# A change to a kernel

A Trainium2 kernel in Tile for eight cores. Each change is traced through the code before it is run; then its result is given, and at the end why.

## The inputs

From the reference program:

~~~python
D_MODEL = 1024
BATCH = 1
SEQ = 512
DEPTH = 4
N_MIXERS = 3
N_A_LAYERS = (DEPTH + 2) // 3
N_B_LAYERS = (DEPTH + 1) // 3
N_C_LAYERS = DEPTH // 3
NORM_EPS = 1e-6
NEG_BIG = -1e30
LB_FLOOR = 1e-30
A_WIDTH = D_MODEL
A_HEAD_DIM = 128
A_HEADS = A_WIDTH // A_HEAD_DIM
A_CHUNK = 64
B_HEAD_DIM = 64
B_HEADS = D_MODEL // B_HEAD_DIM
B_WIDTH = B_HEADS * B_HEAD_DIM
DILATED_GROUPS = ((128, 1), (512, 4), (2048, 16))
B_N_GROUPS = len(DILATED_GROUPS)
ALIBI_MAX_EXP = 8.0
C_WIDTH = D_MODEL
C_CHUNK = 128
C_GROUPS = 8
C_GROUP_DIM = C_WIDTH // C_GROUPS
kernel_name = 'hybrid_hgrn2_dilated_gmlp'
_drawn_inputs = setup_float32
def setup_float32(seed: int = 0) -> dict:
    key = jax.random.key(0)
    ks = jax.random.split(key, 16)
    nrm = jax.random.normal
    f32 = jnp.float32
    return {
        'x': nrm(ks[0], (BATCH, SEQ, D_MODEL), f32),
        'norm_w': 1.0 + 0.02 * nrm(ks[1], (DEPTH, D_MODEL), f32),
        'a_w_in': nrm(ks[2], (N_A_LAYERS, D_MODEL, 4 * A_WIDTH), f32) * D_MODEL ** -0.5,
        'a_lower_bounds': 0.1 * nrm(ks[3], (N_A_LAYERS, A_WIDTH), f32),
        'a_o_norm_w': 1.0 + 0.02 * nrm(ks[4], (N_A_LAYERS, A_HEAD_DIM), f32),
        'a_w_out': nrm(ks[5], (N_A_LAYERS, A_WIDTH, D_MODEL), f32) * A_WIDTH ** -0.5,
        'b_w_in': nrm(ks[6], (N_B_LAYERS, D_MODEL, (3 * B_N_GROUPS + 1) * B_WIDTH), f32) * D_MODEL ** -0.5,
        'b_q_norm_w': 1.0 + 0.02 * nrm(ks[7], (N_B_LAYERS, B_N_GROUPS, B_HEAD_DIM), f32),
        'b_k_norm_w': 1.0 + 0.02 * nrm(ks[8], (N_B_LAYERS, B_N_GROUPS, B_HEAD_DIM), f32),
        'b_w_out': nrm(ks[9], (N_B_LAYERS, B_WIDTH, D_MODEL), f32) * B_WIDTH ** -0.5,
        'c_w_in': nrm(ks[10], (N_C_LAYERS, D_MODEL, 3 * C_WIDTH), f32) * D_MODEL ** -0.5,
        'c_v_norm_w': 1.0 + 0.02 * nrm(ks[11], (N_C_LAYERS, C_WIDTH), f32),
        'c_v_norm_b': 0.02 * nrm(ks[12], (N_C_LAYERS, C_WIDTH), f32),
        'c_w_s': nrm(ks[13], (N_C_LAYERS, C_GROUPS, C_CHUNK, C_CHUNK), f32) * C_CHUNK ** -0.5,
        'c_b_s': 1.0 + 0.1 * nrm(ks[14], (N_C_LAYERS, C_GROUPS, C_CHUNK), f32),
        'c_w_out': nrm(ks[15], (N_C_LAYERS, C_WIDTH, D_MODEL), f32) * C_WIDTH ** -0.5,
    }
def setup_float32(seed=0):
    import zlib
    import numpy as np
    out = dict(_drawn_inputs(seed))
    spreads = {}
    factors = {'a_lower_bounds': 8.0,
     'a_o_norm_w': 3.845,
     'b_q_norm_w': 8.0,
     'b_k_norm_w': 8.0,
     'c_v_norm_w': 8.0,
     'c_v_norm_b': 8.0}
    for name, (base, spread) in spreads.items():
        noise = np.random.default_rng([zlib.crc32(name.encode()), seed]).standard_normal(out[name].shape)
        drawn = base * np.exp(spread * noise) if base else spread * noise
        out[name] = __import__('jax').numpy.asarray(drawn.astype(out[name].dtype))
    for name, factor in factors.items():
        out[name] = (out[name] * factor).astype(out[name].dtype)
    return out
def setup_inputs():
    return {k: jnp.asarray(v).astype(jnp.bfloat16) for k, v in setup_float32(0).items()}
~~~

## The kernel

This version passes the check below.

~~~python
import ml_dtypes
import numpy as np
import concourse.bass as bass
import concourse.tile as tile
from concourse import mybir
from concourse.dve_ops import TENSOR_MUL_SAT
BF = mybir.dt.bfloat16
F32 = mybir.dt.float32
F32R = mybir.dt.float32r
ACT = mybir.ActivationFunctionType
ALU = mybir.AluOpType
AX = mybir.AxisListType
GROUPS = [list(range(8))]
P = 128
H = 256
LEVELS = (64, 32, 16, 8, 4, 2, 1)
FLOOR = -44.0
EPS = 1e-6
MASKED = 1e30
NLE = "natural_log_exp_and_others"
GELU = "gelu_apprx_tanh_and_others"
def input_shard_spec():
    return {}
def _level_masks():
    s = np.arange(P)[:, None]
    t = np.arange(P)[None, :]
    out = [s == t]
    for half in reversed(LEVELS[1:]):
        same = (s // (2 * half)) == (t // (2 * half))
        second = (np.arange(P) // half) % 2 == 1
        out.append((same & ((s // half) % 2 == 0))[:, second])
    return np.concatenate(out, axis=1).astype(ml_dtypes.bfloat16)
def _spans():
    t = np.arange(P)[:, None]
    u = np.arange(P)[None, :]
    out = [t <= u, t > u]
    for half in reversed(LEVELS):
        ref = (u // (2 * half)) * 2 * half + half - 1
        out.append(((u <= ref) & (t > u) & (t <= ref)) | ((u > ref) & (t > ref) & (t <= u)))
    return np.stack(out, axis=1).astype(ml_dtypes.bfloat16)
def _slopes():
    h = np.arange(16)
    rows = np.stack([np.exp2(-8.0 * (g * 16 + h + 1) / 48.0) for g in range(3)], axis=-1)
    rows = -rows * np.array([1.0, 4.0, 4.0])
    return rows.reshape(8, 6).astype(np.float32)
def _distances():
    p = np.arange(P)
    j, i, c = p // 64, (p % 64) // 2, p % 2
    blocks = []
    for half, tiles in ((0, ((0, 0), (0, 1))), (1, ((0, 1), (1, 0), (1, 1)))):
        for q in range(2):
            t = H * half + P * c + 4 * i + 2 * q + j
            for kh, kc in tiles:
                key = H * kh + P * kc + 4 * (p % 32) + 2 * (p // 64) + (p // 32) % 2
                d = t[:, None] - key[None, :]
                blocks.append(np.where((d >= 0) & (d <= 128), d, MASKED))
    def dil(half, khalf, mod):
        s = 32 * c + i
        d = (64 * half + s)[:, None] - (64 * khalf + s)[None, :]
        ok = (j[:, None] == j[None, :]) & (d >= 0) & (d % mod == 0) & (d <= 128)
        return np.where(ok, d, MASKED)
    blocks += [dil(0, 0, 1), dil(0, 0, 4)]
    blocks += [dil(1, 0, 4), dil(1, 0, 1), dil(1, 1, 1), dil(1, 1, 4)]
    return np.concatenate(blocks, axis=1).astype(ml_dtypes.bfloat16)
G0_OFF = {(0, 0): 0, (0, 1): 256, (1, 0): 512, (1, 1): 896}
NG0 = 1280
NDIST = 2048
def kernel(tc: tile.TileContext, ins: dict, outs: list) -> None:
    nc = tc.nc
    pid = nc.partition_id()
    dep = lambda cls: mybir.DependencyInfo(cls, mybir.DependencyReason.DATA)
    phase = {"load": None, "ops": [], "name": None}
    def order(a, b):
        tc.add_manual_dep(a.ins, b.ins.name, dep(mybir.DependencyClass.NoSync), reason="act table phase")
    def table(name):
        if phase["name"] == name:
            return
        ld = nc.scalar.preload_act_table_set(name)
        for o in phase["ops"]:
            order(ld, o)
        if phase["load"] is not None:
            order(ld, phase["load"])
        phase["load"], phase["ops"], phase["name"] = ld, [], name
    def act(*a, **k):
        i = nc.scalar.activation(*a, **k)
        order(i, phase["load"])
        phase["ops"].append(i)
        return i
    copy = lambda o, i, **k: nc.scalar.activation(o, i, ACT.Copy, **k)
    square = lambda o, i, **k: nc.scalar.activation(o, i, ACT.Square, **k)
    mine = lambda off=0: bass.ds(pid * P + off, P)
    mul, add, sub = ALU.mult, ALU.add, ALU.subtract
    V, G, M = nc.vector, nc.gpsimd, nc.tensor.matmul
    with (
        tc.block(name="body", schedule_with_timeline_sim=True),
        tc.sbuf_pool(name="w", bufs=1) as wp,
        tc.sbuf_pool(name="rot", bufs=2) as rot,
        tc.psum_pool(name="ps", bufs=3) as ps,
        tc.psum_pool(name="psb", bufs=2) as psb,
        tc.psum_pool(name="pso", bufs=1) as pso,
        tc.psum_pool(name="pst", bufs=2) as pst,
    ):
        early = rot.tile([P, 2, 4, 1024], BF, name="early", tag="late", bufs=1)
        xn = early[:, 0, :, :]
        stage = early[:, 1, :, :].rearrange("p a (b n) -> p (a b) n", n=P).rearrange("p (s k) n -> p s k n", k=8)
        x_v = ins["x"][0].rearrange("(c p) n -> p c n", p=P)
        a_v = ins["a_w_in"][0].rearrange("(k p) n -> p k n", p=P)
        NR = 72
        rows = wp.tile([NR, P], BF, name="rows")
        ident = wp.tile([P, P], BF, name="ident")
        ident_d = nc.inline_tensor(np.eye(P).astype(ml_dtypes.bfloat16), name="ident_d")
        nc.scalar.dma_start(out=ident[:], in_=ident_d[:])
        nc.sync.dma_start(out=xn[:, 0, :], in_=x_v[:, 0, :])
        nc.sync.dma_start(out=xn[:, 1, :], in_=x_v[:, 1, :])
        nc.scalar.dma_start(out=rows[0:32, :], in_=ins["norm_w"][:, :].rearrange("l (k p) -> (l k) p", p=P))
        nc.sync.dma_start(out=stage[:, 0, :, :], in_=a_v[:, :, mine(1024)])
        spb = rot.tile([P, 9, P], BF, name="spb", tag="S")
        spans_d = nc.inline_tensor(_spans(), name="spans_d")
        qkn = lambda w: ins[w][0].unsqueeze(1).broadcast_to([3, 2, 64])
        split = lambda r: r.rearrange("p (a b) -> p a b", a=2)
        for i, s in ((1, 0), (2, 2), (3, 3)):
            nc.sync.dma_start(out=stage[:, i, :, :], in_=a_v[:, :, mine(s * 1024)])
            if i == 1:
                nc.sync.dma_start(out=rows[36:40, :], in_=ins["norm_w"][:, mine()])
                nc.sync.dma_start(out=rows[32:34, :], in_=ins["a_lower_bounds"][:, mine()])
                nc.sync.dma_start(out=rows[34:36, :], in_=ins["a_o_norm_w"][:, :])
                nc.sync.dma_start(out=spb[:], in_=spans_d[:])
        nc.sync.dma_start(out=xn[:, 2:4, :], in_=x_v[:, 2:4, :])
        nc.sync.dma_start(out=rows[64:65, :], in_=ins["c_v_norm_w"][:, mine()])
        nc.sync.dma_start(out=rows[65:66, :], in_=ins["c_v_norm_b"][:, mine()])
        nc.sync.dma_start(out=split(rows[66:69, :]), in_=qkn("b_q_norm_w"))
        nc.sync.dma_start(out=split(rows[69:72, :]), in_=qkn("b_k_norm_w"))
        def load_w(dst, src, sections, after=None):
            v = src.rearrange("(k p) n -> p k n", p=P)
            for i, s in enumerate(sections):
                d = nc.sync.dma_start(out=dst[:, :, i, :], in_=v[:, :, mine(s * 1024)])
                if after is not None:
                    tc.add_manual_dep(d.ins, after.ins.name, dep(mybir.DependencyClass.Sync), reason="late load")
        xo = wp.tile([P, 4, P], BF, name="xo")
        masks = wp.tile([P, 4 * P], BF, name="masks")
        masks_d = nc.inline_tensor(_level_masks(), name="masks_d")
        nc.sync.dma_start(out=masks[:], in_=masks_d[:])
        nc.sync.dma_start(out=xo[:], in_=x_v[:, :, mine()])
        wAo = [wp.tile([P, 8, 1, P], BF, name=f"wAo{i}") for i in range(2)]
        load_w(wAo[0], ins["a_w_out"][0], (0,))
        wB = wp.tile([P, 8, 10, P], BF, name="wB")
        wBo = wp.tile([P, 8, 1, P], BF, name="wBo")
        b_sections = (0, 1, 3, 4, 6, 7, 2, 9, 5, 8)
        def load_b(i, n, after=None):
            load_w(wB[:, :, i : i + n, :], ins["b_w_in"][0], b_sections[i : i + n], after)
        load_b(0, 8)
        negsl = wp.tile([P, 6], F32, name="negsl")
        negsl_d = nc.inline_tensor(_slopes(), name="negsl_d")
        nc.sync.dma_start(out=negsl[:], in_=negsl_d[bass.ds(pid, 1), :].broadcast_to([P, 6]))
        dist = rot.tile([P, NDIST], BF, name="dist", tag="dist", bufs=1)
        dist_d = nc.inline_tensor(_distances(), name="dist_d")
        nc.sync.dma_start(out=dist[:], in_=dist_d[:])
        def late_load(out, in_, after):
            d = nc.sync.dma_start(out=out, in_=in_)
            tc.add_manual_dep(d.ins, after.ins.name, dep(mybir.DependencyClass.Sync), reason="late load")
        ws = wp.tile([P, P], BF, name="ws")
        bsb = wp.tile([P, P], BF, name="bsb")
        def const(shape, val, name, dt=F32):
            t = wp.tile(shape, dt, name=name)
            V.memset(t[:], val)
            return t
        table(NLE)
        ones = const([P, P], 1.0, "ones", BF)
        one1 = const([P, 1], 1.0, "one1")
        pm64 = [const([P, 2, 64], 0.0, f"pm64{i}", BF) for i in range(2)]
        eps_c = const([P, 1], EPS, "eps_c")
        neghalf = const([P, 2], -0.5, "neghalf")
        blk = const([P, P], 0.0, "blk", BF)
        V.memset(blk[0:64, 0:64], 1.0)
        V.memset(blk[64:128, 64:128], 1.0)
        identf = wp.tile([P, P], F32, name="identf")
        V.tensor_copy(identf[:], ident[:])
        spans = wp.tile([P, 9, P], F32R, name="spans")
        cols = wp.tile([P, NR], F32, name="cols")
        cols0_ps = pst.tile([P, 32], BF, name="cols0_ps", tag="tp")
        nc.tensor.transpose(cols0_ps[:], rows[0:32, :], ident[0:32, 0:32])
        V.tensor_copy(cols[:, 0:32], cols0_ps[:])
        nw = lambda l, k: cols[:, l * 8 + k : l * 8 + k + 1]
        own_w = [cols[:, 37 + l : 38 + l] for l in range(3)]
        lnsb = wp.tile([P, 2, 2], F32, name="lnsb")
        negom = wp.tile([P, 2, 2], F32, name="negom")
        V.memset(lnsb[:, 0, 0:1], 1e-30)
        V.memset(lnsb[:, 0, 1:2], 1.0)
        V.memset(negom[:, 0, 0:1], -1.0)
        V.memset(negom[:, 0, 1:2], 1.0)
        lb = wp.tile([P, 4], F32, name="lb")
        qkw = wp.tile([P, 6], F32, name="qkw")
        def own_cols():
            cols_ps = pst.tile([P, 8], BF, name="cols_ps", tag="tp")
            nc.tensor.transpose(cols_ps[:], rows[32:40, :], ident[32:40, 32:40])
            V.tensor_copy(cols[:, 32:40], cols_ps[:])
        def late_cols():
            cols_ps = pst.tile([P, 8], BF, name="cols_ps2", tag="tp")
            nc.tensor.transpose(cols_ps[:], rows[64:72, :], ident[64:72, 64:72])
            V.tensor_copy(cols[:, 64:72], cols_ps[:])
            V.tensor_scalar(qkw[:, 0:6:2], cols[:, 66:69], 0.125, None, mul)
            V.tensor_copy(qkw[:, 1:6:2], cols[:, 69:72])
        def floored_mul(out, a, b):
            V.custom_op(TENSOR_MUL_SAT, out=out, in0=a, in1=b, s0=3.0e38, s1=FLOOR)
        def sigmoid(dst, src):
            act(dst, src, ACT.Exp, scale=-1.0)
            act(dst, dst, ACT.Ln, bias=one1[:])
            act(dst, dst, ACT.Exp, scale=-1.0)
        def late_params():
            V.tensor_tensor(lb[:, 0:1], cols[:, 33:34], cols[:, 32:33], sub)
            V.tensor_scalar(lb[:, 1:2], lb[:, 0:1], FLOOR, None, ALU.max)
            V.tensor_scalar(lb[:, 2:3], lb[:, 0:1], -1.0, FLOOR, mul, ALU.max)
            sigmoid(lb[:, 1:3], lb[:, 1:3])
            V.tensor_scalar(lnsb[:, 1, 0:1], lb[:, 1:2], 1e-30, None, ALU.max)
            V.tensor_tensor(lnsb[:, 1, 1:2], lb[:, 2:3], lnsb[:, 1, 0:1], add)
            V.tensor_scalar(negom[:, 1, 0:1], lb[:, 2:3], -1.0, None, mul)
            V.tensor_copy(negom[:, 1, 1:2], lb[:, 2:3])
        wsT = wp.tile([P, P], BF, name="wsT")
        c1 = wp.tile([P, P], F32, name="c1")
        def spatial_consts():
            G.affine_select(ws[:], ws[:], pattern=[[-1, P]], compare_op=ALU.is_ge, fill=0.0, base=0, channel_multiplier=1)
            wsT_ps = pst.tile([P, P], BF, name="wsT_ps", tag="tp")
            nc.tensor.transpose(wsT_ps[:], ws[:], ident[:])
            V.tensor_copy(wsT[:], wsT_ps[:])
            w1_ps = pst.tile([P, P], F32, name="w1_ps", tag="tp")
            M(w1_ps[:], ones[:], wsT[:], start=True, stop=True)
            V.scalar_tensor_tensor(c1[:], w1_ps[:], cols[:, 65:66], bsb[:], mul, add)
        xown = wp.tile([P, 2, H], F32, name="xown")
        def own_residual():
            xo_ps = pst.tile([P, 4, P], BF, name="xo_ps", tag="tp")
            for c in range(4):
                nc.tensor.transpose(xo_ps[:, c, :], xo[:, c, :], ident[:])
            V.tensor_copy(xown[:].rearrange("p a b -> p (a b)"), xo_ps[:].rearrange("p a b -> p (a b)"))
        evy = [[wp.tile([P, 8, H], BF, name=f"evy{i}{h}") for h in range(2)] for i in range(2)]
        evx = [[wp.tile([P, 8, H], BF, name=f"evx{i}{h}") for h in range(2)] for i in range(2)]
        evr = [[wp.tile([8, H], BF, name=f"evr{i}{h}") for h in range(2)] for i in range(3)]
        evs = [wp.tile([P, 8, 4], F32, name=f"evs{h}") for h in range(2)]
        shared = [t[:] for pair in evy + evx + evr for t in pair] + [t[:] for t in evs]
        with tc.collective(replica_groups=GROUPS, shared_outs=shared, sems=26) as cc:
            nsem = [0]
            def gather(dst, src, pattern="R p f -> S p R f"):
                s = cc.sems[nsem[0]]
                nsem[0] += 1
                dst = dst if isinstance(dst, bass.AP) else dst[:]
                inc = cc.remote_dma_broadcast_einops(dst, src, remote_sem=s, repeat=pattern)
                cc.wait_inc(s, inc, acquire=[dst])
            def part(t, c):
                return t[:].rearrange("p a b -> p (a b)")[:, c * 1024 : (c + 1) * 1024].rearrange("p (r f) -> p r f", f=P)
            def rsqrt(dst, src, scale):
                act(dst, src, ACT.Ln, bias=eps_c[0 : dst.shape[0], :], scale=scale)
                act(dst, dst, ACT.Exp, scale=-0.5)
            def stats(rows_):
                ss = ps.tile([P, H], F32, name="ss", tag="mm")
                M(ss[:], ones[0:8, :], rows_[:], start=True, stop=True)
                rb = rot.tile([P, H], F32, name="rb", tag="rb")
                rsqrt(rb[:], ss[:], 1.0 / 1024)
                return rb, ss
            def pow_rsqrt(y, x):
                G.tensor_tensor(y, x, neghalf[:], ALU.pow)
            def stats_cols(rows_):
                pt = ps.tile([P, 2], F32, name="scol", tag="mm")
                for c in range(2):
                    M(pt[:, c : c + 1], rows_[:, c * P : (c + 1) * P], ones[0:8, 0:1], start=True, stop=True)
                r = rot.tile([P, 2, 2], F32, name="rc2", tag="rc2")
                V.tensor_scalar(r[:, 0, :], pt[:], 1.0 / 1024, EPS, mul, add)
                rr = rot.tile([P, 2], F32, name="rc3", tag="rc3")
                pow_rsqrt(rr[:], r[:, 0, :])
                return rr[:]
            def cols_to_row(rc, behind=None):
                rps = ps.tile([P, H], F32, name="rps", tag="mm")
                for c in range(2):
                    t = M(rps[:, c * P : (c + 1) * P], rc[:, c : c + 1].broadcast_to([P, P]), identf[:], start=True, stop=True)
                    if behind is not None:
                        order(t, behind)
                rb = rot.tile([P, H], F32, name="rb", tag="rb")
                copy(rb[:], rps[:])
                return rb
            def token_col(rb, name, views):
                pt = pst.tile([P, 2], F32, name=name + "_ps", tag="tp")
                for c, v in enumerate(views):
                    M(pt[:, c : c + 1], v(rb[0:1, :]), one1[0:1, :], start=True, stop=True)
                r = rot.tile([P, 2], F32, name=name, tag=name)
                V.tensor_copy(r[:], pt[:])
                return r
            nat = [lambda a, c=c: a[..., c * P : (c + 1) * P] for c in range(2)]
            pair = nat
            odd = [lambda a, c=c: a.rearrange("p (m c) -> p c m", c=2)[:, c] for c in range(2)]
            def to_b(dst, c):
                return dst.rearrange("p (q j i c) -> p c i q j", q=2, j=2, c=2)[:, c]
            def from_b(dst, q):
                return dst.rearrange("p (c i q j) -> p q j i c", c=2, q=2, j=2)[:, q]
            last = [None]
            def proj_T(out, xt, w, s, behind=None):
                for k in range(8):
                    last[0] = M(out, w(k, s), xt[:, k, :], start=(k == 0), stop=(k == 7))
                    if k == 0 and behind is not None:
                        order(last[0], behind)
            def proj_tok(out, xt, view, rhs, behind=None):
                for k in range(8):
                    t = M(out, view(xt[:, k, :]), rhs(k), start=(k == 0), stop=(k == 7))
                    if k == 0 and behind is not None:
                        order(t, behind)
            def out_proj(l, hf, w):
                yt = evy[l % 2][hf]
                xh = xown[:, hf, :]
                xw = rot.tile([P, H], F32, name="xw", tag="xw")
                G.tensor_scalar(xw[:], xh, own_w[l], None, mul)
                zo = ps.tile([P, 2, H], F32, name="zo", tag="mm")
                z, sr = zo[:, 0, :], zo[0:1, 1, :]
                proj_T(z[:], yt, lambda k, s: w[:, k, 0, :], 0)
                anchor = last[0]
                msg = rot.tile([P, H], BF, name="msg", tag="msg")
                if l == 0:
                    t4 = lambda a, c: a[:, c * P : (c + 1) * P].rearrange("p (i q j) -> p i q j", q=2, j=2)
                    for c in range(2):
                        V.scalar_tensor_tensor(to_b(msg[:], c), t4(z[:], c), own_w[l], t4(xw[:], c), mul, add)
                else:
                    marks["msg", l, hf] = V.scalar_tensor_tensor(msg[:], z[:], own_w[l], xw[:], mul, add)
                V.tensor_tensor(xh, z[:], xh, add)
                xs = rot.tile([P, H], BF, name="xs", tag="xs")
                square(xs[:], xh)
                M(sr[:], ones[:, 0:1], xs[:], start=True, stop=True)
                row = rot.tile([1, H], BF, name="row", tag="row")
                if l == 0:
                    for c in range(2):
                        copy(to_b(row[:], c), t4(sr[:], c))
                else:
                    copy(row[:], sr[:])
                if True:
                    gather(evx[l % 2][hf], msg[:])
                gather(evr[l][hf], row[:], "R p f -> S (R p) f")
                return anchor
            obank = pso.tile([P, 2 * H], F32, name="obank")
            state = {}
            marks = {}
            def layer_a(l, i, hf, w, xt, scales, rcol, gate={}):
                zfq = ps.tile([P, 2, H], F32, name="zfq", tag="mm")
                proj_T(zfq[:, 0, :], xt, w, 0)
                rb = scales()
                fq = rot.tile([P, 3, H], F32, name="fq", tag="fq")
                sg = rot.tile([P, 3, H], F32, name="sg", tag="sg")
                floored_mul(fq[:, 0, :], zfq[:, 0, :], rb[:])
                lf = rot.tile([P, 2, H], F32, name="lf", tag="lf")
                act(fq[:, 0, :], fq[:, 0, :], ACT.Exp, scale=-1.0)
                act(lf[:, 1, :], fq[:, 0, :], ACT.Ln, bias=one1[:])
                act(lf[:, 0, :], fq[:, 0, :], ACT.Ln, bias=lnsb[:, i, 1:2], scale=lnsb[:, i, 0:1])
                V.tensor_tensor(lf[:, 0, :], lf[:, 0, :], lf[:, 1, :], sub)
                yield
                proj_T(zfq[:, 1, :], xt, w, 1, gate.get("q"))
                floored_mul(fq[:, 1, :], zfq[:, 1, :], rb[:])
                sigmoid(sg[:, 1, :], fq[:, 1, :])
                yield
                lt_ps = pst.tile([P, 2, P], F32, name="lt_ps", tag="tp")
                for c in range(2):
                    nc.tensor.transpose(lt_ps[:, c, :], lf[:, 0, c * P : (c + 1) * P], identf[:])
                lt = rot.tile([P, 2, P], F32R, name="lt", tag="b")
                V.tensor_copy(lt[:], lt_ps[:])
                act(sg[:, 0, :], lf[:, 1, :], ACT.Exp, scale=-1.0)
                zvg = ps.tile([P, 2, H], F32, name="zvg", tag="mm")
                v = rot.tile([P, 2, P], BF, name="v", tag="v")
                kk = rot.tile([P, H], BF, name="kk", tag="kk")
                V.tensor_scalar(kk[:], sg[:, 0, :], negom[:, i, 0:1], negom[:, i, 1:2], mul, add)
                qq = rot.tile([P, H], BF, name="qq", tag="qq")
                G.tensor_tensor(qq[:], fq[:, 1, :], sg[:, 1, :], mul)
                E = rot.tile([P, 9, H], BF, name="E", tag="E")
                dec = rot.tile([P, 2], F32, name="dec", tag="dec")
                for o in range(0, 9, 2):
                    n = min(2, 9 - o)
                    D = psb.tile([P, 2, 2, P], F32, name="D", tag="at")
                    for c in range(2):
                        M(D[:, 0:n, c, :], lt[:, c, :], spans[:, o : o + n, :], start=True, stop=True)
                    act(E[:, o : o + n, :].rearrange("p l (c s) -> p l c s", c=2), D[:, 0:n], ACT.Exp)
                    if o == 0:
                        act(dec[:], D[:, 0, :, P - 1], ACT.Exp)
                        V.tensor_tensor(E[:, 1, :], E[:, 1, :], kk[:], mul)
                        V.tensor_tensor(E[:, 0, :], E[:, 0, :], qq[:], mul)
                        continue
                    for j in range(o, o + n):
                        half = 1 << (j - 2)
                        r = lambda a: a.rearrange("p (n h s) -> p n h s", h=2, s=half)
                        e = r(E[:, j, :])
                        eng = G if j in (3, 5, 7) else V
                        V.tensor_tensor(e[:, :, 0, :], e[:, :, 0, :], r(kk[:])[:, :, 0, :], mul)
                        eng.tensor_tensor(e[:, :, 1, :], e[:, :, 1, :], r(qq[:])[:, :, 1, :], mul)
                rcol_ = rcol(rb)
                for c in range(2):
                    proj_tok(zvg[:, 0, c * P : (c + 1) * P], xt, nat[c], lambda k: w(k, 2))
                for c in range(2):
                    copy(v[:, c, :], zvg[:, 0, c * P : (c + 1) * P], scale=rcol_[:, c : c + 1])
                proj_T(zvg[:, 1, :], xt, w, 3)
                floored_mul(fq[:, 2, :], zvg[:, 1, :], rb[:])
                sigmoid(sg[:, 2, :], fq[:, 2, :])
                gs = rot.tile([P, H], BF, name="gs", tag="gs")
                V.scalar_tensor_tensor(gs[:], fq[:, 2, :], cols[:, 34 + i : 35 + i], sg[:, 2, :], mul, mul)
                yield
                nst = 2 if hf == 0 else 1
                kt_ps = pst.tile([P, 2, P], BF, name="kt_ps", tag="tp")
                for c in range(nst):
                    nc.tensor.transpose(kt_ps[:, c, :], E[:, 1, c * P : (c + 1) * P], ident[:])
                kt = rot.tile([P, 2, P], BF, name="kt", tag="kt")
                copy(kt[:, 0:nst, :], kt_ps[:, 0:nst, :])
                u_ps = pst.tile([P, 2, P], F32, name="u_ps", tag="tp")
                for c in range(nst):
                    M(u_ps[:, c, :], kt[:, c, :], v[:, c, :], start=True, stop=True)
                stf = rot.tile([P, 2, P], F32, name="stf", tag="stf")
                stb = rot.tile([P, 2, P], BF, name="stb", tag="stb")
                prev = state.get(l)
                before = [None if prev is None else prev[1]]
                for c in range(nst):
                    if prev is None:
                        V.tensor_copy(stf[:, c, :], u_ps[:, c, :])
                    else:
                        V.scalar_tensor_tensor(stf[:, c, :], prev[0], dec[:, c : c + 1], u_ps[:, c, :], mul, add)
                    copy(stb[:, c, :], stf[:, c, :])
                    prev = (stf[:, c, :], stb[:, c, :])
                    before.append(prev[1])
                state[l] = prev
                oT = obank[:, 0:H]
                s64 = pst.tile([P, 2, 64], F32, name="s64", tag="tp")
                for c in range(2):
                    cs = slice(c * P, (c + 1) * P)
                    if before[c] is not None:
                        M(oT[:, cs], before[c], E[:, 0, cs], start=True, stop=False)
                    sc = psb.tile([P, 4 * P], F32, name="sc", tag="at")
                    halves = lambda a, half, h: a.rearrange("p (n h s) -> p n h s", h=2, s=half)[:, :, h, :]
                    cols_of = lambda a, j: a[:, P + 64 * j : P + 64 * j + 64].rearrange("p (n s) -> p n s", s=1 << j)
                    t = M(sc[:, 0:P], kk[:, cs], qq[:, cs], start=True, stop=True)
                    if c == 1 and gate.get("sc") is not None:
                        order(t, gate["sc"])
                    for j in range(6):
                        e = E[:, j + 2, cs]
                        M(cols_of(sc[:], j), e, halves(e, 1 << j, 1), start=True, stop=True)
                    pm = rot.tile([P, 4 * P], BF, name="pm", tag="pm")
                    V.tensor_tensor(pm[:], sc[:], masks[:], mul)
                    e = E[:, 8, cs]
                    M(s64[:, c, :], e, e[:, 64:P], start=True, stop=True)
                    copy(pm64[hf][0:64, c, :], s64[0:64, c, :])
                    M(oT[:, cs], v[:, c, :], pm[:, 0:P], start=before[c] is None, stop=False)
                    for j in range(6):
                        M(halves(oT[:, cs], 1 << j, 1), v[:, c, :], cols_of(pm[:], j), start=False, stop=False)
                    M(oT[:, c * P + 64 : c * P + P], v[:, c, :], pm64[hf][:, c, :], start=False, stop=True)
                tails = ((0, H),) if (l, hf) != (3, 1) else ((0, P), (P, P))
                for t, (o, n) in enumerate(tails):
                    sl = slice(o, o + n)
                    osq = rot.tile([P, H], BF, name="osq", tag="xs")
                    square(osq[:, 0:n], oT[:, sl])
                    og = rot.tile([P, H], F32, name="og", tag="og")
                    V.tensor_tensor(og[:, 0:n], oT[:, sl], gs[:, sl], mul)
                    oss = pst.tile([P, H], F32, name="oss", tag="tp")
                    M(oss[:, 0:n], ones[:], osq[:, 0:n], start=True, stop=True)
                    ro = rot.tile([P, H], F32, name="ro", tag="ro")
                    rsqrt(ro[:, 0:n], oss[:, 0:n], 1.0 / P)
                    y = rot.tile([P, H], BF, name="y", tag="y")
                    marks["ya", l, hf] = V.tensor_tensor(y[:, 0:n], og[:, 0:n], ro[:, 0:n], mul)
                    gather(evy[l % 2][hf] if len(tails) == 1 else part(evy[1][1], t), y[:, 0:n])
                yield
            v0 = wp.tile([P, 4, P], BF, name="v0")
            v12 = wp.tile([P, 2, 2, 2, P], BF, name="v12")
            def layer_b(hf, bias, gate={}):
                xt = evx[0][hf]
                wb = lambda k, s: wB[:, k, s, :]
                qT = qk[:, 0:3, 2 + hf, :]
                for g in range(3):
                    z = ps.tile([P, 2, H], F32, name="z", tag="mm")
                    proj_T(z[:, 0, :], xt, wb, 2 * g, gate.get(g))
                    proj_T(z[:, 1, :], xt, wb, 2 * g + 1)
                    if g == 0:
                        rb, ss = stats(evr[0][hf])
                        erow = rot.tile([1, H], BF, name="erow", tag="erow")
                        rn = token_col(rb, "rcol", odd)
                        rc = token_col(rb, "rcol4", pair)
                        marks[hf] = V.tensor_scalar(erow[:], ss[0:1, :], 64 * EPS / 1024, 64 * EPS * EPS, mul, add)
                    sq = rot.tile([P, 2, H], BF, name="sq", tag="sq")
                    square(sq[:], z[:])
                    s2 = psb.tile([P, 2, H], F32, name="s2", tag="at")
                    M(s2[:], blk[:], sq[:], start=True, stop=False)
                    M(s2[:], ones[0:1, :], erow[:].unsqueeze(1).broadcast_to([1, 2, H]), start=False, stop=True)
                    r2 = rot.tile([P, 2, H], F32, name="r2", tag="r2")
                    act(r2[:], s2[:], ACT.Ln, scale=1.0 / 64)
                    act(r2[:], r2[:], ACT.Exp, scale=-0.5)
                    V.scalar_tensor_tensor(qT[:, g, :], z[:, 0, :], qkw[:, 2 * g : 2 * g + 1], r2[:, 0, :], mul, mul)
                    kv = (lambda a: a.rearrange("p (m c) -> p c m", c=2)) if g == 0 else (lambda a: a)
                    ko = kT[:, g, hf, :]
                    ko = ko.rearrange("p (c m) -> p c m", c=2) if g == 0 else ko
                    marks["k", hf, g] = V.scalar_tensor_tensor(ko, kv(z[:, 1, :]), qkw[:, 2 * g + 1 : 2 * g + 2], kv(r2[:, 1, :]), mul, mul)
                    yield
                n0, n12 = (256, 256) if hf == 0 else (384, 512)
                nn = n0 + n12
                nblk = nn // P
                lo = 0 if hf == 0 else 128
                kflat = lambda g: kT[:, g].rearrange("p a b -> p (a b)")
                blocks = [(1, 0), (2, 0)] if hf == 0 else [(2, 0), (1, 0), (1, 1), (2, 1)]
                def scores(jp, h):
                    hp = slice(h * 64, h * 64 + 64)
                    q = lambda g: pair[jp](qT[hp, g, :])
                    kp = lambda g, kh: pair[jp](kT[hp, g, kh, :])
                    sa = psb.tile([P, 384], F32, name="sa", tag="at")
                    M(sa[:, 0:n0], q(0), kflat(0)[hp, lo : lo + n0], start=True, stop=True)
                    sb = psb.tile([P, 512], F32, name="sb", tag="at")
                    for n, (g, kh) in enumerate(blocks):
                        M(sb[:, n * P : (n + 1) * P], q(g), kp(g, kh), start=True, stop=True)
                    S = rot.tile([P, 896], F32, name="S", tag="S")
                    st_ = rot.tile([P, 4], F32, name="st_", tag="st_", bufs=5)
                    o0 = G0_OFF[hf, jp]
                    o12 = NG0 + (0 if hf == 0 else 256)
                    V.tensor_tensor_reduce(S[:, 0:n0], sa[:, 0:n0], bias[:, h, o0 : o0 + n0], 1.0, -3.0e38, add, ALU.max, st_[:, 0:1])
                    V.tensor_tensor_reduce(
                        S[:, n0:nn], sb[:, 0:n12], bias[:, h, o12 : o12 + n12], 1.0, st_[:, 0:1], add, ALU.max, st_[:, 1:2]
                    )
                    V.tensor_scalar(st_[:, 1:2], st_[:, 1:2], -1.0, None, mul)
                    pr = rot.tile([P, 896], BF, name="pr", tag="pr", bufs=4)
                    act(pr[:, 0:nn], S[:, 0:nn], ACT.Exp, bias=st_[:, 1:2], accum_out=st_[:, 2:3])
                    V.reciprocal(st_[:, 3:4], st_[:, 2:3])
                    return pr, st_
                o_pair = [None]
                def values(jp, h, pr, st_, o_n):
                    hp = slice(h * 64, h * 64 + 64)
                    pT_ps = pst.tile([P, 7, P], BF, name="pT_ps", tag="tp")
                    for m in range(nblk):
                        nc.tensor.transpose(pT_ps[:, m, :], pr[:, m * P : (m + 1) * P], ident[:])
                    pT = rot.tile([P, 7, P], BF, name="pT", tag="pT")
                    hb = 2 if hf == 0 else 5
                    V.tensor_copy(pT[:, 0:hb, :], pT_ps[:, 0:hb, :])
                    copy(pT[:, hb:nblk, :], pT_ps[:, hb:nblk, :])
                    if h == 0:
                        o_pair[0] = obank[:, 0:P].rearrange("p (h n) -> p h n", h=2)
                    o_ps = o_pair[0][:, h, :]
                    for m in range(nblk):
                        if m < n0 // P:
                            vv = v0[:, lo // P + m, hp]
                        else:
                            g, kh = blocks[m - n0 // P]
                            vv = v12[:, kh, jp, g - 1, hp]
                        M(o_ps, pT[:, m, :], vv, start=(m == 0), stop=(m == nblk - 1))
                    if hf == 0:
                        copy(o_n[:, hp], o_ps, scale=st_[:, 3:4])
                    else:
                        V.tensor_scalar(o_n[:, hp], o_ps, st_[:, 3:4], None, mul)
                its = [(jp, h) for jp in range(2) for h in range(2)]
                probs = [scores(*its[0])]
                zv = ps.tile([P, 2, H], F32, name="zv", tag="mm")
                for c in range(2):
                    proj_tok(zv[:, 0, c * P : (c + 1) * P], xt, odd[c], lambda k: wB[:, k, 6, :])
                    copy(v0[:, 2 * hf + c, :], zv[:, 0, c * P : (c + 1) * P], scale=rn[:, c : c + 1])
                proj_T(zv[:, 1, :], xt, wb, 7)
                ga = rot.tile([P, 2, H], F32, name="ga", tag="b")
                floored_mul(ga[:, 0, :], zv[:, 1, :], rb[:])
                yield
                probs.append(scores(*its[1]))
                zv1 = ps.tile([P, 2, 2, P], F32, name="zv1", tag="mm")
                for jp in range(2):
                    proj_tok(zv1[:, jp], xt, pair[jp], lambda k: wB[:, k, 8:10, :], gate.get("v12") if jp == 0 else None)
                    copy(v12[:, hf, jp], zv1[:, jp], scale=rc[:, jp : jp + 1])
                yield
                for it in its[2:]:
                    probs.append(scores(*it))
                    yield
                sigmoid(ga[:, 1, :], ga[:, 0, :])
                gs = rot.tile([P, H], BF, name="gsb", tag="gs")
                G.tensor_tensor(gs[:], ga[:, 0, :], ga[:, 1, :], mul)
                y = rot.tile([P, H], BF, name="yb", tag="y")
                for n, (jp, h) in enumerate(its):
                    if h == 0:
                        o_n = rot.tile([P, P], BF, name="o_n", tag="o_n")
                    values(jp, h, *probs[n], o_n)
                    if h == 1:
                        oT_ps = pst.tile([P, P], BF, name="oT_ps", tag="tp")
                        marks["oT", hf, jp] = nc.tensor.transpose(oT_ps[:], o_n[:], ident[:])
                        jic = lambda a: a.rearrange("p (j i c) -> p j i c", j=2, c=2)
                        V.tensor_tensor(from_b(y[:], jp), jic(oT_ps[:]), jic(pair[jp](gs[:])), mul)
                    if n < 3:
                        yield
                gather(evy[1][hf], y[:])
                yield
            def layer_c(hf, wC):
                xt = evx[1][hf]
                w = lambda k, s: wC[:, k, s, :]
                zvc = ps.tile([P, 2, P], F32, name="zvc", tag="mm")
                proj_tok(zvc[:, 0, :], xt, nat[0], lambda k: w(k, 0))
                rn = stats_cols(evr[1][hf])
                proj_tok(zvc[:, 1, :], xt, nat[1], lambda k: w(k, 0))
                gv = rot.tile([P, 2, P], F32, name="gv", tag="b")
                stt = rot.tile([P, 4], F32, name="stt", tag="stt")
                junk = rot.tile([P, P], F32, name="junk", tag="og")
                table(GELU)
                for c in range(2):
                    act(gv[:, c, :], zvc[:, c, :], ACT.Gelu_apprx_tanh, scale=rn[:, c : c + 1], accum_out=stt[:, c : c + 1])
                    V.tensor_tensor_reduce(junk[:], gv[:, c, :], gv[:, c, :], 1.0, 0.0, mul, add, stt[:, 2 + c : 3 + c])
                gather(evs[hf], stt[:])
                yield
                zug = ps.tile([P, 2, H], F32, name="zug", tag="mm")
                proj_T(zug[:, 0, :], xt, w, 1, marks.get(("ug", hf)))
                proj_T(zug[:, 1, :], xt, w, 2)
                rb = cols_to_row(rn, marks.get(("ug", hf)))
                uu = rot.tile([P, H], F32, name="uu", tag="lf")
                V.tensor_tensor(uu[:], zug[:, 0, :], rb[:], mul)
                gg = rot.tile([P, H], F32, name="ggc", tag="fq")
                V.tensor_tensor(gg[:], zug[:, 1, :], rb[:], mul)
                act(uu[:], uu[:], ACT.Gelu_apprx_tanh)
                th = rot.tile([P, H], F32, name="th", tag="ro")
                act(th[:], gg[:], ACT.Tanh, scale=0.5)
                V.scalar_tensor_tensor(th[:], th[:], 1.0, gg[:], add, mul)
                ug = rot.tile([P, H], F32, name="ug", tag="sg")
                V.scalar_tensor_tensor(ug[:], th[:], 0.5, uu[:], mul, mul)
                if hf == 1:
                    table(NLE)
                yield
                tot = rot.tile([P, 4], F32, name="tot", tag="tot")
                i0 = V.tensor_reduce(tot[:], evs[hf][:].rearrange("p r f -> p f r"), AX.X, add)
                m = rot.tile([P, 4, 2], F32, name="m", tag="m")
                i1 = V.tensor_scalar(m[:, 0, :], tot[:, 0:2], 1.0 / 1024, None, mul)
                if hf == 1:
                    order(marks["msg", 2, 0], i0)
                    order(i1, marks["msg", 2, 0])
                V.tensor_tensor(m[:, 1, :], m[:, 0, :], m[:, 0, :], mul)
                V.scalar_tensor_tensor(m[:, 2, :], tot[:, 2:4], 1.0 / 1024, m[:, 1, :], mul, sub)
                V.tensor_scalar(m[:, 2, :], m[:, 2, :], 0.0, EPS, ALU.max, add)
                pow_rsqrt(m[:, 3, :], m[:, 2, :])
                vn = rot.tile([P, 2, P], BF, name="vn", tag="v")
                for c in range(2):
                    V.tensor_scalar(vn[:, c, :], gv[:, c, :], m[:, 0, c : c + 1], m[:, 3, c : c + 1], sub, mul)
                sT = ps.tile([P, 2, P], F32, name="sT", tag="mm")
                for c in range(2):
                    marks["sT"] = M(sT[:, c, :], vn[:, c, :], wsT[:], start=True, stop=True)
                sv = rot.tile([P, 2, P], F32, name="sv", tag="og")
                V.scalar_tensor_tensor(sv[:], sT[:], cols[:, 64:65], c1[:].unsqueeze(1).broadcast_to([P, 2, P]), mul, add)
                y = rot.tile([P, H], BF, name="yc", tag="y")
                V.tensor_tensor(y[:], sv[:].rearrange("p a b -> p (a b)"), ug[:], mul)
                gather(evy[0][hf], y[:])
                yield
            xt0 = rot.tile([P, 8, 2, H], F32R, name="xt0", tag="x16", bufs=1)
            wA0 = rot.tile([P, 4, 8, P], F32R, name="wA0", tag="wA0", bufs=1)
            wa0 = lambda k, s: wA0[:, s, k, :]
            ssc = wp.tile([P, 4], F32, name="ssc")
            def input_half(hf):
                junk = rot.tile([P, 1024], BF, name="junk0", tag="S")
                for c in range(2):
                    square(junk[:], xn[:, 2 * hf + c, :], accum_out=ssc[:, 2 * hf + c : 2 * hf + c + 1])
                rc = ssc[:, 2 * hf : 2 * hf + 2]
                rsqrt(rc, rc, 1.0 / 1024)
                for k2 in range(4):
                    xp = ps.tile([P, 2, 2, P], BF, name="xp", tag="mm")
                    for kk_ in range(2):
                        for c in range(2):
                            k = 2 * k2 + kk_
                            nc.tensor.transpose(xp[:, kk_, c, :], xn[:, 2 * hf + c, k * P : (k + 1) * P], ident[:])
                    for kk_ in range(2):
                        k = 2 * k2 + kk_
                        src = xp[:, kk_].rearrange("p a b -> p (a b)")
                        if k in ((6, 7) if hf == 0 else (1, 4, 6)):
                            copy(xt0[:, k, hf, :], src, scale=nw(0, k))
                        else:
                            V.tensor_scalar(xt0[:, k, hf, :], src, nw(0, k), None, mul)
                return cols_to_row(rc), rc
            def keep_warm(n):
                t = ps.tile([P, 4, P], F32, name="warm", tag="mm")
                for i in range(n):
                    M(t[:], ones[:], ones[:].unsqueeze(1).broadcast_to([P, 4, P]), start=True, stop=True)
            def fill(n, after):
                t = obank[:, H:].rearrange("p (h n) -> p h n", h=2)
                for i in range(n):
                    m = M(t, ones[:], ones[:].unsqueeze(1).broadcast_to([P, 2, P]), start=True, stop=True)
                    if i == 0:
                        order(m, after)
            keep_warm(10)
            rb0, rc0 = input_half(0)
            G.tensor_copy(wA0[:, 0], stage[:, 0])
            G.tensor_copy(wA0[:, 1], stage[:, 1])
            G.tensor_copy(spans[:], spb[:])
            G.tensor_copy(wA0[:, 3], stage[:, 3])
            V.tensor_copy(wA0[:, 2], stage[:, 2])
            late_cols()
            own_cols()
            gate_a = {}
            A = [layer_a(0, 0, 0, wa0, xt0[:, :, 0, :], lambda: rb0, lambda rb: rc0), None]
            for _ in range(3):
                next(A[0])
            rb1, rc1 = input_half(1)
            A[1] = layer_a(0, 0, 1, wa0, xt0[:, :, 1, :], lambda: rb1, lambda rb: rc1, gate_a)
            next(A[1])
            next(A[1])
            own_residual()
            next(A[0])
            next(A[1])
            gate_a["sc"] = out_proj(0, 0, wAo[0])
            next(A[1])
            load_b(8, 2, marks["ya", 0, 0])
            late_cols()
            late_params()
            bias = rot.tile([P, 2, NDIST], F32, name="bias", tag="wA0", bufs=1)
            qk = rot.tile([P, 4, 4, H], F32R, name="qk", tag="x16", bufs=1)
            kT = qk[:, 0:3, 0:2, :]
            def bias_cols(parts):
                first = True
                for g, a, b in parts:
                    for h in range(2):
                        for o in range(a, b, 512):
                            e = min(o + 512, b)
                            sl = negsl[:, 3 * h + g : 3 * h + g + 1].broadcast_to([P, e - o])
                            i = G.tensor_tensor(bias[:, h, o:e], dist[:, o:e], sl, mul)
                            if first:
                                tc.keep_in_program_order(i)
                            first = False
            bias_cols(((0, 0, 512), (1, NG0, NG0 + 128), (2, NG0 + 128, NG0 + 256)))
            keep_warm(8)
            gate_b, gate_b1 = {}, {}
            def nxt(gen, n=1):
                for _ in range(n):
                    next(gen)
            B = [layer_b(0, bias, gate_b), layer_b(1, bias, gate_b1)]
            next(B[0])
            next(B[0])
            gate_b[2] = out_proj(0, 1, wAo[0])
            bias_cols(((0, 512, NG0), (2, NG0 + 256, NG0 + 384), (1, NG0 + 384, NG0 + 640), (2, NG0 + 640, NDIST)))
            nxt(B[0], 5)
            nxt(B[1])
            mark = marks["k", 0, 2]
            late = rot.tile([P, 8 * 8, P], BF, name="late", tag="late", bufs=1)
            lv = lambda o, n: late[:, o * 8 : (o + n) * 8, :].rearrange("p (k a) n -> p k a n", a=n)
            wC, wCo, wA1 = lv(0, 3), lv(3, 1), lv(4, 4)
            load_w(wBo, ins["b_w_out"][0], (0,), mark)
            late_load(ws[:], ins["c_w_s"][0][bass.ds(pid, 1)].rearrange("o t s -> (o t) s"), mark)
            late_load(bsb[:], ins["c_b_s"][0][bass.ds(pid, 1), :].broadcast_to([P, P]), mark)
            load_w(wC, ins["c_w_in"][0], (1, 0, 2), mark)
            load_w(wCo, ins["c_w_out"][0], (0,), mark)
            load_w(wA1, ins["a_w_in"][1], (1, 0, 2, 3), mark)
            load_w(wAo[1], ins["a_w_out"][1], (0,), mark)
            nxt(B[0], 2)
            nxt(B[1])
            nxt(B[0], 2)
            nxt(B[1])
            spatial_consts()
            nxt(B[1])
            gate_b1["v12"] = out_proj(1, 0, wBo)
            nxt(B[1], 6)
            C = [layer_c(hf, wC) for hf in range(2)]
            nxt(C[0])
            nxt(B[1])
            marks["ug", 0] = marks["oT", 1, 1]
            nxt(C[0])
            fill(6, marks["oT", 1, 1])
            x1 = out_proj(1, 1, wBo)
            fill(8, x1)
            nxt(C[0])
            nxt(C[1], 2)
            fill(8, out_proj(2, 0, wCo))
            nxt(C[1])
            fill(4, marks["sT"])
            wa1 = lambda k, s: wA1[:, k, s, :]
            def a1(hf, gate={}):
                return layer_a(
                    3, 1, hf, wa1, evx[0][hf], lambda: stats(evr[2][hf])[0], lambda rb: token_col(rb, "rcol", nat), gate
                )
            gate_q = {}
            A[0] = a1(0, gate_q)
            nxt(A[0])
            gate_q["q"] = out_proj(2, 1, wCo)
            nxt(A[0], 2)
            A[1] = a1(1)
            nxt(A[1], 2)
            nxt(A[0])
            nxt(A[1])
            o_v = outs[0][0].rearrange("(c p) (r n) -> p c r n", p=P, n=P)
            def final(hf):
                xf_ps = pst.tile([P, 2, P], F32, name="xf_ps", tag="tp")
                for c in range(2):
                    nc.tensor.transpose(xf_ps[:, c, :], xown[:, hf, c * P : (c + 1) * P], identf[:])
                xtok = rot.tile([P, 2, P], F32, name="xtok", tag="xw")
                copy(xtok[:], xf_ps[:])
                zf = ps.tile([P, 2, P], F32, name="zfin", tag="mm")
                fin = rot.tile([P, 2, P], BF, name="fin", tag="msg")
                for c in range(2):
                    if hf == 0:
                        proj_tok(zf[:, c, :], evy[1][0], nat[c], lambda k: wAo[1][:, k, 0, :])
                    else:
                        proj_tok(zf[:, c, :], part(evy[1][1], c), lambda a: a, lambda k: wAo[1][:, k, 0, :])
                        V.tensor_tensor(fin[:, c, :], zf[:, c, :], xtok[:, c, :], add)
                        dst = part(evx[1][1], c)
                        gather(dst, fin[:, c, :])
                        nc.sync.dma_start(out=o_v[:, 2 + c], in_=dst)
                if hf == 0:
                    V.tensor_tensor(fin[:], zf[:], xtok[:], add)
                    dst = evx[1][0]
                    gather(dst, fin[:].rearrange("p a b -> p (a b)"))
                    e_v = dst[:].rearrange("p r (c n) -> p c r n", n=P)
                    for c in range(2):
                        nc.sync.dma_start(out=o_v[:, c], in_=e_v[:, c])
            final(0)
            next(A[1])
            final(1)
~~~

## The check

Each version is built for the chip and then run in the instruction-level simulator with its race detector on. The run must end, and the outputs must be finite and agree with the reference within bounds. A version can fail by a data race, a semaphore race, a deadlock, NaN or inf, wrong values, a read of memory that it has not written, or a refusal by the build. The simulator fills memory that was never written with NaN and refuses most reads of bytes that still belong to an earlier tile. Tile gives a tile its slot at its first write; tiles of one tag take their slots in the order in which the code first writes them, while other ready work may be reordered; a deadlock over slots is found when the kernel is built.

## Change 1, to the kernel above

~~~diff
--- before.py
+++ after.py
@@ -348,11 +348,12 @@
                 yield
                 proj_T(zfq[:, 1, :], xt, w, 1, gate.get("q"))
                 floored_mul(fq[:, 1, :], zfq[:, 1, :], rb[:])
+                rcol_ = rcol(rb)
                 sigmoid(sg[:, 1, :], fq[:, 1, :])
                 yield
                 lt_ps = pst.tile([P, 2, P], F32, name="lt_ps", tag="tp")
                 for c in range(2):
-                    nc.tensor.transpose(lt_ps[:, c, :], lf[:, 0, c * P : (c + 1) * P], identf[:])
+                    marks["lt", l, hf] = nc.tensor.transpose(lt_ps[:, c, :], lf[:, 0, c * P : (c + 1) * P], identf[:])
                 lt = rot.tile([P, 2, P], F32R, name="lt", tag="b")
                 V.tensor_copy(lt[:], lt_ps[:])
                 act(sg[:, 0, :], lf[:, 1, :], ACT.Exp, scale=-1.0)
@@ -382,13 +383,14 @@
                         eng = G if j in (3, 5, 7) else V
                         V.tensor_tensor(e[:, :, 0, :], e[:, :, 0, :], r(kk[:])[:, :, 0, :], mul)
                         eng.tensor_tensor(e[:, :, 1, :], e[:, :, 1, :], r(qq[:])[:, :, 1, :], mul)
-                rcol_ = rcol(rb)
-                for c in range(2):
-                    proj_tok(zvg[:, 0, c * P : (c + 1) * P], xt, nat[c], lambda k: w(k, 2))
-                for c in range(2):
-                    copy(v[:, c, :], zvg[:, 0, c * P : (c + 1) * P], scale=rcol_[:, c : c + 1])
+                if l == 3:
+                    yield
                 proj_T(zvg[:, 1, :], xt, w, 3)
                 floored_mul(fq[:, 2, :], zvg[:, 1, :], rb[:])
+                for c in range(2):
+                    proj_tok(zvg[:, 0, c * P : (c + 1) * P], xt, nat[c], lambda k: w(k, 2))
+                for c in range(2):
+                    copy(v[:, c, :], zvg[:, 0, c * P : (c + 1) * P], scale=rcol_[:, c : c + 1])
                 sigmoid(sg[:, 2, :], fq[:, 2, :])
                 gs = rot.tile([P, H], BF, name="gs", tag="gs")
                 V.scalar_tensor_tensor(gs[:], fq[:, 2, :], cols[:, 34 + i : 35 + i], sg[:, 2, :], mul, mul)
@@ -439,6 +441,8 @@
                     for j in range(6):
                         M(halves(oT[:, cs], 1 << j, 1), v[:, c, :], cols_of(pm[:], j), start=False, stop=False)
                     M(oT[:, c * P + 64 : c * P + P], v[:, c, :], pm64[hf][:, c, :], start=False, stop=True)
+                if l == 3:
+                    yield
                 tails = ((0, H),) if (l, hf) != (3, 1) else ((0, P), (P, P))
                 for t, (o, n) in enumerate(tails):
                     sl = slice(o, o + n)
@@ -447,7 +451,7 @@
                     og = rot.tile([P, H], F32, name="og", tag="og")
                     V.tensor_tensor(og[:, 0:n], oT[:, sl], gs[:, sl], mul)
                     oss = pst.tile([P, H], F32, name="oss", tag="tp")
-                    M(oss[:, 0:n], ones[:], osq[:, 0:n], start=True, stop=True)
+                    marks["oss", l, hf] = M(oss[:, 0:n], ones[:], osq[:, 0:n], start=True, stop=True)
                     ro = rot.tile([P, H], F32, name="ro", tag="ro")
                     rsqrt(ro[:, 0:n], oss[:, 0:n], 1.0 / P)
                     y = rot.tile([P, H], BF, name="y", tag="y")
@@ -757,7 +761,11 @@
             gate_q["q"] = out_proj(2, 1, wCo)
             nxt(A[0], 2)
             A[1] = a1(1)
-            nxt(A[1], 2)
+            nxt(A[1])
+            nxt(A[0])
+            nxt(A[1])
+            nxt(A[0])
+            nxt(A[1])
             nxt(A[0])
             nxt(A[1])
             o_v = outs[0][0].rearrange("(c p) (r n) -> p c r n", p=P, n=P)
@@ -785,6 +793,7 @@
                     e_v = dst[:].rearrange("p r (c n) -> p c r n", n=P)
                     for c in range(2):
                         nc.sync.dma_start(out=o_v[:, c], in_=e_v[:, c])
+            nxt(A[1])
             final(0)
-            next(A[1])
+            nxt(A[1])
             final(1)
~~~

### Trace

1. Hunks in order.
   - `rcol_ = rcol(rb)` moves to before `sigmoid(sg[:, 1, :], ...)`. For l=3 it touches tag "tp" (`rcol_ps`) and tag "rcol".
   - `marks["lt", l, hf]` records a transpose.
   - After the E loop, `if l == 3: yield` is added. `proj_T(zvg[:, 1, :], xt, w, 3)` and its `floored_mul` now precede the two `proj_tok` groups on `zvg[:, 0]` and the copies into `v`, for l=0 as well.
   - `if l == 3: yield` is added between the `oT` matmuls and the tails (`obank`).
   - `marks["oss", l, hf]` records a matmul.
   - The driver interleaves A[0] and A[1] differently, and one more step of A[1] precedes `final(0)`.

2. Do the generator steps add up? For l=3 the stops are now y1 (after `lf`), y2 (after the q sigmoid), y3 (after E), y4 (after `gs`), y5 (after `oT`) and y6 (end). The driver runs A0:y1, `out_proj(2, 1)`, A0:y2, A0:y3, A1:y1, A0:y4, A1:y2, A0:y5, A1:y3, A0:y6, A1:y4, A1:y5, `final(0)`, A1:y6, `final(1)`. Each generator is advanced six times, so no StopIteration occurs and no gather is left untraced. For l=0 there are still four stops and the old driver calls: A0 gets 3+1, A1 gets 2+1+1. Counts hold.

3. The moved `rcol_`. Who writes `rb` before it? `rb = scales()` runs in the y1 stretch, so the name exists. For l=0 the lambdas return `rc0` or `rc1`, whose value comes from `input_half` before the generator is built. For l=3, `token_col` writes both columns of `pt` and copies them to `r`, read at y4 by `copy(v..., scale=rcol_[:, c : c + 1])`. Tag "rcol" has two slots: A0 takes one in y2, A1 the other in its y2, which is traced after A0's y4. The layer_b users finished much earlier. Operands are the same as before: SBUF `rb[0:1]`, SBUF `one1`, PSUM output, VectorE copy. Closed.

4. The reordered halves of `zvg`. The tile is [128, 2, 256] fp32, 2048 bytes per partition, exactly one bank. Can a later `start=True` damage the first group? `proj_T` opens at k=0 and closes at k=7 on columns 256..511. Then `proj_tok` c=0 opens on columns 0..127; the Trainium skill's PSUM page says `first_mm` clears the bits of the whole 2 KiB bank over the written quadrants but not the data. The g group needs no further accumulation, so its sums stay readable. c=1 opens after c=0 has closed, likewise harmless. Matmuls on TensorE start and complete in program order.

5. Question on the same bank: `floored_mul(fq[:, 2, :], zvg[:, 1, :], rb[:])` reads on VectorE while `proj_tok` writes columns 0..255 of that bank. That pairing would be a collision if unordered. Both are accesses to the one tile `zvg`, and same-bank accesses of two engines within a tensor are serialized, so `proj_tok` waits for the read. The read depends only on the closed g group and `rb`, not on `proj_tok`, so no cycle forms. The ACT copies then wait for `proj_tok`. No uninitialised part is read: both halves are fully written before their readers.

6. `obank` is the suspicious buffer: `oT = obank[:, 0:H]` is one region for both halves, and a yield now separates its writes from its readers. Does A1 overwrite it before A0's tails read it? A0 writes in the stretch to y5; its tails (`square(osq...)`, `og`) are traced in the stretch to y6. Between them runs only A1 y2→y3: `lt_ps`, the D matmuls (tag "at"), and E; none names `obank`. A1's first `oT` write lies in y4→y5, after A0:y6. The write-after-read dependency therefore points the right way and Tile puts the wait there. A1's `oT` is then held across `final(0)`, which uses `xf_ps`, `xtok`, `zfin` and `fin`, not `obank`. `fill` writes `obank[:, H:]` with `start=True`, but its last call, `fill(4, marks["sT"])`, is traced before A0 exists and moves nowhere in this diff. Closed by the order `nxt(A[0])`, `nxt(A[1])`, `nxt(A[1])`.

7. The state handover. A1 reads `prev = state.get(l)` in y4→y5, and A0 sets `state[l] = prev` in y4→y5 of its own, earlier in the driver. So A1 has `before[0]` non-None, giving `start=True` on the inter-chunk matmul, and A0's `stf`/`stb` tiles sit in the other slot of two. `kt[:, 0:nst]` with nst=1 for hf=1 is fully written before use. Unbroken.

8. Slot cycles, in code order of first writes.
   - "mm", three slots: `zfq0`, `ss0`, `zo(2,1)`, `zfq1`, `ss1`, `zvg0`, `zvg1`, `zfin`. When `zvg0` is first written, only `zfq1` is still needed by later code; `zfq0` ended in y2. `zvg0` dies inside its own stretch, `zfq1` in A1:y2. `zvg1` has free room. No slot waits on a later writer.
   - "tp", two slots: `rcol_ps`, `lt_ps`, `kt_ps`, `u_ps`, `s64`, `oss` and `xf_ps` each finish inside one stretch, so none is held across a yield.
   - "at", two slots: D and `sc` are consumed in their stretch.
   - "fq", "sg", "lf", "b", "kk", "qq", "E", "dec", "gs", "v", "rb": one tile per half, two slots, and the earlier layer_c tiles (`ggc`, `ug`, `uu`, `gv`, `vn`) have their last reads before A0's matching writes are traced, since `nxt(C[1])` precedes `a1(0)`.
   - "xs", "og", "ro", "y": A0's in y6, A1's pairs in its y6, each consumed in code order.

9. Engine neighbours and forced edges. `gate.get("q")` for A0 is `out_proj(2, 1)`'s anchor, set before y2, so the edge points backward in code. A1 uses an empty gate. The two new marks have no reader and add no edge. All ACT functions in these stretches follow `table(NLE)`, issued in C[1]'s second stretch; no table switch lies between.

10. Semaphores and peers. Gathers in order: `out_proj(2, 1)` pair, A0's `y` into `evy[1][0]`, `final(0)`, A1's two parts, `final(1)`'s two. The old code had `final(0)` before the tails of A1 too, so `cc.sems[nsem[0]]` indices and the total are the same. Could a peer's A0 message land in `evy[1][0]` while `out_proj(1, 0)` here still reads it? The peer's `y` needs `evx[0][0]` from this core, sent after layer C used `evx[1][0]`, to which this core contributed only after `out_proj(1, 0)`'s matmuls. `final(0)` reads `evy[1][0]` after the acquire of A0's gather. The chain stands.

11. Weighing: no fault was found in counts, slots, bank use, state order or gather order. The riskiest new access is the shared `obank[:, 0:H]` left live across a yield; the driver's `nxt(A[0])` before A1's y4→y5 stretch closes it. The flipped `zvg` groups come second, closed by the same-tile bank dependency and by closed groups. The forecast is that the version passes.

Verdict before the run: it passes the check (chance of passing: 92 in 100).

### Result

The version passed the check.

## Why change 1 passed

A near version deadlocked:

~~~text
concourse.bass_interp.DeadlockException: Deadlock detected!
Core 0, ins I-1879, InstMatmult from kernel.py::452 deadlocked waiting for instruction I-1889, InstMatmult from kernel.py::356 to start in instruction I-1879
Core 0, ins I-1881, InstActivation from kernel.py::85 deadlocked waiting for instruction I-1879, InstMatmult from kernel.py::452 to complete in instruction I-1881
Core 0, ins I-1882, InstActivation from kernel.py::85 deadlocked waiting for instruction I-1881, InstActivation from kernel.py::85 to complete in instruction I-1882
[cut]
~~~

From that version to this one:

~~~diff
--- before.py
+++ after.py
@@ -442,4 +442,6 @@
                         M(halves(oT[:, cs], 1 << j, 1), v[:, c, :], cols_of(pm[:], j), start=False, stop=False)
                     M(oT[:, c * P + 64 : c * P + P], v[:, c, :], pm64[hf][:, c, :], start=False, stop=True)
+                if l == 3:
+                    yield
                 tails = ((0, H),) if (l, hf) != (3, 1) else ((0, P), (P, P))
                 for t, (o, n) in enumerate(tails):
@@ -764,6 +766,7 @@
             nxt(A[1])
             nxt(A[0])
-            nxt(A[1], 2)
-            order(marks["oss", 3, 0], marks["lt", 3, 1])
+            nxt(A[1])
+            nxt(A[0])
+            nxt(A[1])
             o_v = outs[0][0].rearrange("(c p) (r n) -> p c r n", p=P, n=P)
             def final(hf):
@@ -791,5 +794,6 @@
                     for c in range(2):
                         nc.sync.dma_start(out=o_v[:, c], in_=e_v[:, c])
+            nxt(A[1])
             final(0)
-            next(A[1])
+            nxt(A[1])
             final(1)
~~~

The change wants A[0]'s `oss` matmul to issue after A[1]'s `lt` transposes. It gets this by code order alone: the added `if l == 3: yield` before `tails` parks A[0], and the driver runs A[1]'s `lt` stretch, then A[0]'s tails. `marks["lt", ...]` and `marks["oss", ...]` are recorded but never read, so no edge is added.

The near version had no such stop. `nxt(A[0])` wrote `oss` first, `nxt(A[1], 2)` wrote `lt_ps` later, and `order(marks["oss", 3, 0], marks["lt", 3, 1])` then made the earlier matmul wait for the later one. The message shows it: I-1879 waits for I-1889 "to start"; counting lines, 452 is the `oss` matmul and 356 the `lt` transpose. I-1881 and I-1882 are likely `rsqrt`'s Ln and Exp, behind it.

Both instructions are on TensorE, and `oss` and `lt_ps` share tag "tp". The rule, from the check's description, is that tiles of one tag are first written in code order. So `oss` had to precede `lt`, against the edge. Whether a NoSync edge would stall a chip is not run.

Holding `oT` in `obank` across the new yield is safe, because A[1]'s first `oT` write comes after A[0]'s tails.

The trace in hindsight. The forecast was right. Step 2's stop-by-stop order and step 9's "The two new marks have no reader and add no edge" decide it; step 6 closes the live `obank[:, 0:H]`. Recounted: each l=3 generator advances six times, each l=0 generator four; `zvg` is 2 × 256 × 4 = 2048 bytes, one bank; the A[0] tails precede A[1]'s first `oT` write. No step rested on left-out lines. The result settles, for the simulator, the doubts on slots, on the flipped `zvg` groups and on the shared `obank`.

To carry over. When two generators are interleaved, check each manual order edge against code order: an edge making a TensorE instruction that first writes its tile wait for one that writes a later tile of the same tag cannot be met. Reorder the code with a yield, then recount the stops.
